# A change to a kernel

A Trainium2 kernel in raw Bass. Each change is traced through the code before it is run; then its result is given, and at the end why.

## The inputs

From the reference program:

~~~python
D_MODEL = 2048
BATCH = 1
SEQ = 256
DEPTH = 1
M_HEADS = 4
M_HEAD_DIM = 256
M_WIDTH = M_HEADS * M_HEAD_DIM
M_CHUNK = 64
M_CONV = 4
A_HEADS = 8
A_HEAD_DIM = 128
A_WIDTH = A_HEADS * A_HEAD_DIM
MOBA_BLOCK = 256
MOBA_TOPK = 3
Q_CHUNK = 16
REL_BUCKETS = 32
REL_MAX_DIST = 128
N_GROUPS = 4
EXP_PER_GROUP = 8
N_EXPERTS = N_GROUPS * EXP_PER_GROUP
TOP_K_IN_GROUP = 2
D_FF_EXPERT = 256
N_BRANCH = 2
RMS_EPS = 1e-6
LN_EPS = 1e-5
IN_COLS = 4 * M_WIDTH + 2 * M_HEADS + 3 * A_WIDTH + N_BRANCH * D_MODEL
kernel_name = 'hybrid_mlstm_moba_hmoe'
_drawn_inputs = setup_inputs
def setup_inputs(seed: int = 0) -> dict:
    key = jax.random.key(seed)
    ks = jax.random.split(key, 20)
    f32 = jnp.float32
    def nrm(k, shape, scale):
        return jax.random.normal(k, shape, f32) * scale
    i_bias = nrm(ks[4], (DEPTH, M_HEADS), 0.1)
    f_bias = jnp.linspace(3.0, 6.0, M_HEADS, dtype=f32)[None, :] + nrm(ks[5], (DEPTH, M_HEADS), 0.1)
    return {
        'x': nrm(ks[0], (BATCH, SEQ, D_MODEL), 1.0),
        'norm1_g': 1.0 + nrm(ks[1], (DEPTH, D_MODEL), 0.02),
        'w_in': nrm(ks[2], (DEPTH, D_MODEL, IN_COLS), D_MODEL ** -0.5),
        'conv_w': nrm(ks[3], (DEPTH, M_CONV, 2 * M_WIDTH), M_CONV ** -0.5),
        'if_bias': jnp.concatenate([i_bias, f_bias], axis=-1),
        'mnorm_g': 1.0 + nrm(ks[6], (DEPTH, M_WIDTH), 0.02),
        'w_branch_m': nrm(ks[7], (DEPTH, M_WIDTH, D_MODEL), M_WIDTH ** -0.5),
        'w_branch_a': nrm(ks[8], (DEPTH, A_WIDTH, D_MODEL), A_WIDTH ** -0.5),
        'w_out': nrm(ks[9], (DEPTH, D_MODEL, D_MODEL), D_MODEL ** -0.5),
        'rel_bias': nrm(ks[10], (REL_BUCKETS, A_HEADS), 0.5),
        'norm2_g': 1.0 + nrm(ks[11], (DEPTH, D_MODEL), 0.02),
        'w_grp': nrm(ks[12], (DEPTH, D_MODEL, N_GROUPS), D_MODEL ** -0.5),
        'b_grp': nrm(ks[13], (DEPTH, N_GROUPS), 0.01),
        'w_exp': nrm(ks[14], (DEPTH, D_MODEL, N_EXPERTS), D_MODEL ** -0.5),
        'b_exp': nrm(ks[15], (DEPTH, N_EXPERTS), 0.01),
        'w1': nrm(ks[16], (DEPTH, N_EXPERTS, D_MODEL, D_FF_EXPERT), D_MODEL ** -0.5),
        'w3': nrm(ks[17], (DEPTH, N_EXPERTS, D_MODEL, D_FF_EXPERT), D_MODEL ** -0.5),
        'w2': nrm(ks[18], (DEPTH, N_EXPERTS, D_FF_EXPERT, D_MODEL), D_FF_EXPERT ** -0.5),
        'final_g': 1.0 + nrm(ks[19], (D_MODEL,), 0.02),
    }
def setup_inputs(seed=0):
    import zlib
    import numpy as np
    out = dict(_drawn_inputs(seed))
    spreads = {}
    factors = {'mnorm_g': 3.285, 'b_grp': 4.928, 'b_exp': 11.581, 'final_g': 8.509, 'norm2_g': 2.76}
    for name, (base, spread) in spreads.items():
        noise = np.random.default_rng([zlib.crc32(name.encode()), seed]).standard_normal(out[name].shape)
        drawn = base * np.exp(spread * noise) if base else spread * noise
        out[name] = __import__('jax').numpy.asarray(drawn.astype(out[name].dtype))
    for name, factor in factors.items():
        out[name] = (out[name] * factor).astype(out[name].dtype)
    return out
~~~

## The kernel

This version passes the check below. Parts that the changes do not touch are left out, as marked.

~~~python
from contextlib import ExitStack, contextmanager
import numpy as np
import concourse.bass as bass
from concourse import mybir
F32 = mybir.dt.float32
F32R = mybir.dt.float32r
I32 = mybir.dt.int32
ALU = mybir.AluOpType
ACT = mybir.ActivationFunctionType
AX = mybir.AxisListType
ds = bass.ds
P = 128
T = 256
TT = T // P
D = 2048
DC = D // P
M_HEADS, M_DIM = 4, 256
M_WIDTH = M_HEADS * M_DIM
# ... lines 19 to 22 left out
GROUPS, PER_GROUP = 4, 8
EXPERTS = GROUPS * PER_GROUP
FF = 256
FC = FF // P
# ... lines 27 to 30 left out
COL_QA = COL_IF + 2 * M_HEADS
# ... lines 32 to 34 left out
HALF_K = DC // 2
# ... lines 36 to 41 left out
UNITS_GATES = 2 * D // UNIT
UNITS_BRANCH = D // UNIT
UNITS_OUT = D // UNIT
# ... lines 45 to 55 left out
GROUPS_OUT = TT * D // 512
REV = 384
G1_ROW, CONV_ROW, MN_ROW = 0, DC, DC + CONV * DC
G2_ROW = MN_ROW + M_WIDTH // P
PARAM_ROWS = G2_ROW + DC
# ... lines 61 to 67 left out
class Steps:
    def __init__(self, eng, sem):
        self.eng, self.sem, self.n, self.loops = eng, sem, 0, []
    def done(self, ins):
        ins.then_inc(self.sem, 1)
        self.n += 1
        value = self.n
        for i, per in self.loops:
            value = i * per + value
        self.eng.wait_ge(self.sem, value)
    @contextmanager
    def loop(self, start, end, per):
        entered = self.n
        with self.eng.Fori(start, end) as i:
            self.n -= start * per
            self.loops.append((i, per))
            yield i
            self.loops.pop()
            assert self.n == entered - start * per + per, (self.n - entered + start * per, per)
        self.n = entered + (end - start) * per
def layer(nc, x, norm1_g, w_in, conv_w, if_bias, mnorm_g, w_branch_m, w_branch_a, w_out, rel_bias,
          norm2_g, w_grp, b_grp, w_exp, b_exp, w1, w3, w2, final_g, onehot, out):
    ctx = ExitStack()
    with ctx:
        place = {"at": 2048, "end": 229 * 1000}
        def sb(name, shape, dt=F32, at=None):
            size = int(np.prod(shape[1:])) * 4
            where = place["at"] if at is None else at
            if at is None:
                place["at"] += (size + 31) // 32 * 32
            assert where + size <= place["end"], (name, where + size)
            return nc.alloc_sbuf_tensor_at(name, shape, dt, offset=where)
        def sem(name):
            return ctx.enter_context(nc.semaphore(name))
        KB = 1024
        AT_TOK = place["at"]
        AT_ACT = AT_TOK + 24 * KB
        AT_WRAW = AT_ACT + 32 * KB
        AT_WSPLIT = AT_WRAW + 32 * KB
        AT_GATES = AT_WSPLIT + 32 * KB
        AT_QK = AT_GATES + 32 * KB
        AT_SMALL = AT_QK + 32 * KB
        place["at"] = AT_SMALL
        tok = sb("tok", [P, 3, TT, M_WIDTH], at=AT_TOK)
        act_split = sb("act_split", [P, DC, 2, T], F32R, at=AT_ACT)
        wraw = sb("wraw", [P, RAW, HALF_K, UNIT], at=AT_WRAW)
        wsplit = sb("wsplit", [P, 2, HALF_K, 2, UNIT], F32R, at=AT_WSPLIT)
        gates = sb("gates", [P, 2 * DC, T], at=AT_GATES)
        xin = sb("xin", [P, TT, D], at=AT_GATES)
        qk = sb("qk", [P, 32, T], at=AT_QK)
        br_split = sb("br_split", [P, DC, 2, T], F32R, at=AT_QK)
# ... lines 119 to 130 stand in the diff
        upto = sb("upto", [P, P])
        before = sb("before", [P, P])
        mask_ts = sb("mask_ts", [P, P])
        mask_st = sb("mask_st", [P, P])
        params = sb("params", [P, PARAM_ROWS])
        g2T = sb("g2T", [P, DC])
        stat = sb("stat", [P, 64])
        power = sb("power", [P, TT])
        AT_PHASE = place["at"]
        pick = sb("pick", [M_HEADS, M_HEADS, P])
        ifb = sb("ifb", [P, 2 * M_HEADS])
        relb = sb("relb", [BUCKETS, A_HEADS])
        ifg = sb("ifg", [P, TT, 2 * M_HEADS])
        lsg = sb("lsg", [P, TT, M_HEADS])
        lst = sb("lst", [P, TT, M_HEADS])
        cum = sb("cum", [P, TT, M_HEADS])
        aa = sb("aa", [P, TT, M_HEADS])
        aaT = negMT = sb("row_by_head", [M_HEADS, T])
        negM = sb("negM", [P, TT, M_HEADS])
        pick_now = sb("pick_now", [M_HEADS, P])
        bn = sb("bn", [P, TT, 6])
        mean_var = sb("mean_var", [P, TT, 2])
        expm = sb("expm", [P, TT, M_HEADS])
# ... lines 154 to 160 left out
        AT_EARLY = AT_CONV + 20 * KB
        param_rows = sb("param_rows", [PARAM_ROWS, P], at=AT_EARLY)
        wif_raw = sb("wif_raw", [P, DC, 2 * M_HEADS], at=AT_EARLY + 512)
        wif = sb("wif", [P, DC, 2, 2 * M_HEADS], F32R, at=AT_EARLY + 1024)
        onehot_s = sb("onehot_s", [BUCKETS, T], at=AT_EARLY + 2048)
        rev = sb("rev", [A_HEADS, REV], at=AT_EARLY + 3072)
        pre = sb("pre", [P, 2, T + CONV - 1], at=AT_CONV + 8 * KB)
        conv = sb("conv", [P, 2, T], at=AT_CONV + 12 * KB)
        csig = sb("csig", [P, 2, T], at=AT_CONV + 16 * KB)
        bsum = sb("bsum", [P, 2, 2, T], at=AT_CONV + 4 * KB)
        osum = sb("osum", [P, TT, UNIT], at=AT_CONV + 8 * KB)
        sqs = sb("sqs", [P, TT, UNIT], at=AT_CONV + 10 * KB)
        x2u = sb("x2u", [P, 2, TT, UNIT], at=AT_CONV + 12 * KB)
        x2T = sb("x2T", [P, 2, 2, T], at=AT_CONV + 16 * KB)
        xsq = sb("xsq", [P, D], at=AT_CONV)
        place["at"] = AT_PHASE
        wrt = sb("wrt", [P, DC, GROUPS + EXPERTS])
        brt = sb("brt", [P, GROUPS + EXPERTS])
        sq2 = sb("sq2", [P, TT, UNITS_OUT])
        lr = sb("lr", [P, TT, GROUPS + EXPERTS])
        iota_e = sb("iota_e", [P, EXPERTS])
        iota_s = sb("iota_s", [P, PAIRS])
        iota_c = sb("iota_c", [P, CHUNKS, SLOTS])
        assert place["at"] - 3 * KB - 256 < AT_CONV, "what is written while w_out streams"
        rt = sb("rt", [P, 5, TT, EXPERTS])
        sc = sb("sc", [P, 12, TT])
        table = sb("table", [P, 6, EXPERTS])
        oh = sb("oh", [P, TT, 2, EXPERTS])
        mk = sb("mk", [P, TT, EXPERTS])
        wt = sb("wt", [P, TT, EXPERTS])
        rank = sb("rank", [P, TT, EXPERTS])
        pos = sb("pos", [P, TT, EXPERTS])
        starts = sb("starts", [P, EXPERTS, CHUNKS])
        starts_i = sb("starts_i", [1, EXPERTS, CHUNKS], I32)
# ... lines 195 to 198 left out
        xe = sb("xe", [P, 2, DC, SLOTS])
        mix = sb("mix", [P, TT, P])
        mixT = sb("mixT", [P, T])
# ... lines 202 to 204 left out
        ys = sb("ys", [P, D])
        ps = ctx.enter_context(nc.psum_tensor("ps", [P, 8, 512], F32))
        rev_dram = nc.dram_tensor("rev_dram", (A_HEADS, REV), F32, kind="Internal").ap()
        x_loaded, par_loaded, consts = sem("x_loaded"), sem("par_loaded"), sem("consts_ready")
        raw_loaded = [sem(f"raw_loaded{i}") for i in range(RAW)]
        rounded, split, used, acc_free = sem("rounded"), sem("split"), sem("used"), sem("acc_free")
        dve_s, act_s, pool_s = sem("dve_step"), sem("act_step"), sem("pool_step")
        squares, normed, turned, hi_ready, bank_free = (sem(n) for n in (
            "squares", "normed", "turned", "hi_ready", "bank_free"))
        param_turned, param_ready, wif_hi, wif_ready = (sem(n) for n in (
            "param_turned", "param_ready", "wif_hi", "wif_ready"))
        rev_summed, rev_ready, rev_stored, flip_loaded = (sem(n) for n in (
            "rev_summed", "rev_ready", "rev_stored", "bias_flipped_loaded"))
        conv_ready, conv_sig = sem("conv_ready"), sem("conv_sigmoid")
        if_summed, absf_ready, expf_ready, onef_ready, lnf_ready, ls_ready, cum_summed, aa_ready = (
            sem(n) for n in ("if_summed", "absf_ready", "expf_ready", "onef_ready", "lnf_ready",
                             "ls_ready", "cum_summed", "aa_ready"))
        aa_turned, aaT_ready, aa_spread, negM_ready, negM_turned, negMT_ready, mt_ready, expm_ready = (
            sem(n) for n in ("aa_turned", "aaT_ready", "aa_spread", "negM_ready", "negM_turned",
                             "negMT_ready", "mt_ready", "expm_ready"))
        o_ready, staged = sem("o_sigmoid_ready"), sem("staged")
        logits, scores, decay_arg, decay_exp = (sem(n) for n in (
            "logits_summed", "scores_summed", "decay_arg", "decay_exp"))
        negmax, prob_exp, prob_ready, scored_ready = (sem(n) for n in (
            "negmax_ready", "prob_exp", "prob_ready", "scored_ready"))
        prob_turned, num_summed, probT_ready, hm_ready, ha_summed, hm_turned, br_hi, br_lo = (
            sem(n) for n in ("prob_turned", "num_summed", "probT_ready", "hm_ready", "ha_summed",
                             "hm_turned", "branch_hi", "branch_lo"))
        root_go, root_done, gate_sig, y_sum, y_hi, y_ready = (sem(n) for n in (
            "root_go", "root_done", "gate_sigmoid", "y_sum", "y_hi", "y_ready"))
        x2_loaded, x2_ready, moe_par, iotas = (sem(n) for n in (
            "x2_loaded", "x2_ready", "expert_params_loaded", "iotas_ready"))
        squares2, x2_turned, x2T_ready, routed, wrt_ready = (sem(n) for n in (
            "squares2", "x2_turned", "x2T_ready", "router_summed", "router_weights_ready"))
        h2hi_ready, h2lo_ready = sem("h2hi_ready"), sem("h2lo_ready")
        gexp_go, gexp_done, mk_ready, rank_summed, sel_ready, xg_summed, xg_act, xg_dve, tab_ready = (
            sem(n) for n in ("group_exp_go", "group_exp_done", "chosen_ready", "rank_summed",
# ... lines 242 to 255 stand in the diff
        wbm_v = w_branch_m.rearrange("(k p) n -> p k n", p=P)
        wba_v = w_branch_a.rearrange("(k p) n -> p k n", p=P)
        x_v = x.rearrange("(t p) d -> p t d", p=P)
        out_v = out.rearrange("(t p) d -> p t d", p=P)
# ... lines 260 to 265 stand in the diff
            eng.wait_ge(tab_ready, 1)
            most = eng.value_load(most_i[0:1, 0:1], min_val=0, max_val=T)
            with eng.If(most < SLOTS + 1):
                experts(1)
# ... lines 270 to 273 left out
        def passes(eng, chunks, steps=None, per=0):
            if chunks == 1:
                yield 0
            elif steps is None:
                with eng.Fori(0, chunks) as c:
                    yield c
            else:
                with steps.loop(0, chunks, per) as c:
# ... lines 282 to 284 left out
        def _(sp):
            sp.dma_start(xin[:], x_v).then_inc(x_loaded, 16)
            def load(slot, src, half):
                if half is not None:
                    sp.wait_ge(split, half + (1 - RAW))
                sp.dma_start(wraw[:, slot], src).then_inc(raw_loaded[slot], 16)
            def pair(col, half):
                for q in range(PAIR_HALVES):
                    load(q, win_v[:, q % 2, :, ds(col + (q // 2) * UNIT, UNIT)],
                         None if half is None else half + q)
            def pairs(start, units, col, unit):
                with sp.Fori(start, units // 2) as i:
                    pair(i * (2 * UNIT) + col, i * PAIR_HALVES + 2 * unit)
            pair(COL_QK, None)
# ... lines 299 to 303 left out
            with sp.Fori(0, UNITS_BRANCH // 2) as i:
# ... lines 305 to 307 left out
            sp.wait_ge(br_lo, M_HEADS + 1)
            sp.dma_start(x2[:], x_v).then_inc(x2_loaded, 16)
            for q in range(PAIR_HALVES):
                load(q, wout_v[:, q // 2, :, (q % 2) * UNIT:(q % 2 + 1) * UNIT], 2 * UNIT_OUT + q)
            with sp.Fori(1, UNITS_OUT // 2) as i:
                for q in range(PAIR_HALVES):
                    load(q, wout_v[:, q % 2, :, ds(i * (2 * UNIT) + (q // 2) * UNIT, UNIT)],
                         i * PAIR_HALVES + 2 * UNIT_OUT + q)
# ... lines 316 to 342 stand in the diff
            for primed in (hm_turned, ha_summed, br_lo, y_sum, y_ready, x2_ready, h_summed, mix_turned, hid_turned,
                           hid_ready, hidT_ready, mixT_ready, y_summed, ys_ready, scattered, added):
                pool.sem_inc(primed, 1)
            for m in (ident, flip, before, mask_ts, mask_st, pick):
# ... lines 347 to 359 left out
            choose(pick, ALU.not_equal, 1.0, 0, [[-1, M_HEADS], [0, P]], 1).then_inc(consts, 1)
            def root(col, n, turn):
                pool.wait_ge(root_go, turn)
                pool.tensor_tensor(stat[:, col:col + n], stat[:, col:col + n], power[:, 0:n], ALU.pow).then_inc(root_done, 1)
            root(2, TT, 1)
            pool.wait_ge(acc_free, UNIT_GATES)
            with steps.loop(0, M_HEADS, 1) as i:
# ... lines 367 to 377 left out
            pool.iota(iota_e[:], pattern=[[1, EXPERTS]], base=-SLOTS, channel_multiplier=0,
# ... lines 379 to 383 left out
            root(22, TT, M_HEADS + 2)
# ... lines 385 to 387 left out
            root(42, TT, M_HEADS + 3)
        @block.scalar
        def _(act):
            steps = Steps(act, act_s)
# ... lines 392 to 396 left out
            act.dma_start(ifb[:], if_bias.partition_broadcast(P)).then_inc(par_loaded, 16)
            act.dma_start(relb[:], rel_bias).then_inc(par_loaded, 16)
            act.dma_start(onehot_s[:], onehot).then_inc(par_loaded, 16)
            act.dma_start(g2T[:], norm2_g.rearrange("(p c) -> p c", c=DC)).then_inc(par_loaded, 16)
            act.wait_ge(x_loaded, 16)
            for t in range(TT):
                act.wait_ge(squares, t)
                act.activation(xsq[:], xin[:, t], ACT.Square, accum_out=stat[:, t:t + 1]).then_inc(squares, 1)
            act.wait_ge(par_loaded, 16 * 9)
            act.activation(wif[:, :, 0], wif_raw[:], ACT.Copy).then_inc(wif_hi, 1)
            def round_half(q, turn, half):
                act.wait_ge(raw_loaded[q % RAW], turn)
                if half is not None:
                    act.wait_ge(used, half - 1)
                act.activation(wsplit[:, q % 2, :, 0], wraw[:, q % RAW], ACT.Copy).then_inc(rounded, 1)
# ... lines 412 to 418 left out
            for g in range(DC // 2):
                act.wait_ge(turned, g + 1)
                for c in range(2):
                    act.activation(act_split[:, 2 * g + c, 0], ps[:, g, c * T:(c + 1) * T], ACT.Copy,
                                   scale=params[:, G1_ROW + 2 * g + c:G1_ROW + 2 * g + c + 1]).then_inc(hi_ready, 1)
# ... lines 424 to 428 left out
            with act.Fori(0, UNITS_QK // 2) as i:
# ... lines 430 to 434 left out
            act.activation(lsg[:], lsg[:], ACT.Exp, scale=-1.0).then_inc(expf_ready, 1)
            act.wait_ge(onef_ready, 1)
            act.activation(lsg[:], lsg[:], ACT.Ln).then_inc(lnf_ready, 1)
            for unit, units in ((UNIT_QKA, UNITS_QKA), (UNIT_VO, UNITS_VO)):
                with act.Fori(0, units // 2) as i:
# ... lines 440 to 443 left out
            with act.Fori(0, UNITS_VA // 2) as i:
# ... lines 445 to 447 left out
            act.activation(expm[:], expm[:], ACT.Exp, scale=-1.0).then_inc(expm_ready, 1)
            with act.Fori(0, M_HEADS) as i:
# ... lines 450 to 455 left out
                for a in range(2):
                    act.wait_ge(negmax, i * 2 + (a + 1))
                    act.activation(prob[:, a, 0:P], ps[:, 4 + a, 0:P], ACT.Exp,
                                   bias=stat[:, 8 + 2 * a:9 + 2 * a], accum_out=stat[:, 12 + 2 * a:13 + 2 * a])
                    act.activation(prob[:, a, P:REV], ps[:, 4 + a, P:REV], ACT.Exp,
                                   bias=stat[:, 9 + 2 * a:10 + 2 * a],
                                   accum_out=stat[:, 13 + 2 * a:14 + 2 * a]).then_inc(prob_exp, 1)
                for q in range(3, 8):
                    ahead(q)
                for a in range(2):
                    act.wait_ge(ha_summed, i * 2 + (a + 2))
                    act.activation(br_split[:, ds(i * 2 + (8 + a), 1), 0], ps[:, 4 + a, 0:T], ACT.Copy).then_inc(br_hi, 1)
                act.wait_ge(hm_turned, i + 2)
                for c in range(2):
                    act.activation(br_split[:, ds(i * 2 + c, 1), 0], ps[:, 6, c * T:(c + 1) * T], ACT.Copy,
                                   scale=params[:, ds(i * 2 + (MN_ROW + c), 1)]).then_inc(br_hi, 1)
# ... lines 472 to 478 left out
            def y_round(n):
                act.wait_ge(y_sum, n + 2)
                act.activation(act_split[:, ds(n * 2, 2), 0], bsum[:, 0], ACT.Copy).then_inc(y_hi, 1)
# ... lines 482 to 488 left out
            with act.Fori(1, UNITS_BRANCH // 2) as i:
# ... lines 490 to 493 left out
            act.dma_start(brt[:, 0:GROUPS], b_grp.partition_broadcast(P)).then_inc(moe_par, 16)
            act.dma_start(brt[:, GROUPS:], b_exp.partition_broadcast(P)).then_inc(moe_par, 16)
            def x2T_copy(u, n):
                act.wait_ge(x2_turned, n + 1)
                act.activation(x2T[:, u], ps[:, u], ACT.Copy).then_inc(x2T_ready, 1)
            def out_unit(i, u, end=False):
# ... lines 500 to 507 left out
                act.activation(x2[:, :, ds(i * (2 * UNIT) + u * UNIT, UNIT)], x2u[:, u], ACT.Copy)
                if not (isinstance(i, int) and n == 0):
                    act.wait_ge(squares2, n)
                for t in range(TT):
                    last = act.activation(sqs[:, t], x2u[:, u, t], ACT.Square, accum_out=sq2[:, t, ds(n, 1)])
# ... lines 513 to 515 left out
            with act.Fori(1, UNITS_OUT // 2 - 1) as i:
# ... lines 517 to 521 left out
            act.wait_ge(root_done, M_HEADS + 2)
            for t in range(TT):
                act.activation(h2n[:, t], x2[:, t], ACT.Copy, scale=stat[:, 22 + t:23 + t])
            for t in range(TT):
                act.activation(h2hi[:, t], x2[:, t], ACT.Copy, scale=stat[:, 22 + t:23 + t]).then_inc(h2hi_ready, 1)
            act.wait_ge(gexp_go, 1)
            for t in range(TT):
                last = act.activation(rt[:, 4, t, 0:GROUPS], lr[:, t, 0:GROUPS], ACT.Exp, bias=sc[:, 1, t:t + 1],
                                      accum_out=sc[:, 2, t:t + 1])
            last.then_inc(gexp_done, 1)
            act.wait_ge(gexp_go, 2)
            act.activation(sc[:, 6], sc[:, 5], ACT.Exp).then_inc(gexp_done, 1)
            for c in range(DC):
# ... lines 535 to 542 stand in the diff
                        s = i * chunks + c
                        for b in range(2):
                            n = s * 2 + b
                            act.wait_ge(h_summed, n + 2)
# ... lines 547 to 563 stand in the diff
            pe.wait_ge(par_loaded, 16 * 9)
            pe.transpose(ps[:, 7, 0:PARAM_ROWS], param_rows[:], ident[0:PARAM_ROWS, 0:PARAM_ROWS]).then_inc(param_turned, 1)
            pe.matmul(ps[0:A_HEADS, 6, 0:T], relb[:], onehot_s[:], start=True, stop=True).then_inc(rev_summed, 1)
            pe.wait_ge(param_ready, 1)
            pe.wait_ge(rev_ready, 1)
            for t in range(TT):
                pe.wait_ge(normed, t + 1)
            for g in range(DC // 2):
# ... lines 572 to 605 left out
            def stage(kind, unit, start, units):
                with pe.Fori(start, units // 2) as i:
                    for q in range(PAIR_HALVES):
                        half(kind, q, i * PAIR_HALVES + (2 * unit + q), i * 2 + (unit + q // 2))
            pe.wait_ge(bank_free, DC)
# ... lines 611 to 614 left out
            for t in range(TT):
                out_if = ps[:, 4, t * 16:(t + 1) * 16]
                for k in range(DC):
                    pe.matmul(out_if, act_split[:, k, 0, t * P:(t + 1) * P], wif[:, k], start=k == 0, stop=False)
                    last = pe.matmul(out_if[:, 0:8], act_split[:, k, 1, t * P:(t + 1) * P], wif[:, k, 0],
                                     start=False, stop=k == DC - 1)
# ... lines 621 to 628 left out
            for t in range(TT):
                last = pe.transpose(ps[0:M_HEADS, 6, t * P:(t + 1) * P], aa[:, t], ident[:])
# ... lines 631 to 633 left out
            for h in range(M_HEADS):
# ... lines 635 to 637 left out
            for t in range(TT):
                last = pe.transpose(ps[0:M_HEADS, 6, t * P:(t + 1) * P], negM[:, t], ident[:])
# ... lines 640 to 642 left out
            with pe.Fori(0, M_HEADS) as i:
# ... lines 644 to 692 left out
            pe.wait_ge(br_lo, M_HEADS + 1)
            with pe.Fori(0, UNITS_BRANCH // 2) as i:
# ... lines 695 to 708 left out
            n_r = GROUPS + EXPERTS
# ... lines 710 to 739 left out
            with pe.Fori(1, UNITS_OUT // 2) as i:
# ... lines 741 to 753 left out
            parts = [part[:].rearrange("p t (q c) -> p t c q", c=DC) for part in (h2hi, h2lo)]
            for c in range(DC):
# ... lines 756 to 761 left out
                last.then_inc(xg_summed, 1)
            def hidden(i, s, b):
                pe.wait_ge(xe_ready, s * 2 + (b + 1))
                pe.wait_ge(w13_loaded[b], i * 32 + 32)
                pe.wait_ge(hid_ready, s * 2 + (b + 1))
                for k in range(DC):
                    for f in range(FC):
                        last = pe.matmul(
                            ps[f * SLOTS:(f + 1) * SLOTS, 0, 0:2 * P].rearrange("p (w f) -> p w f", w=2),
                            xe[:, b, k], w13[b][:, :, k, f * P:(f + 1) * P], start=k == 0, stop=k == DC - 1)
                last.then_inc(h_summed, 1)
            def turn(s, b):
                pe.wait_ge(hidT_ready, s * 2 + (b + 1))
                if b == 0:
                    pe.wait_ge(mixT_ready, s + 1)
                if b == 1:
                    pe.wait_ge(mix_ready, s + 1)
                    for t in range(TT):
                        last = pe.transpose(ps[:, 1, P + t * P:P + (t + 1) * P], mix[:, t], ident[:])
# ... lines 781 to 822 stand in the diff
                    hidden(i, i, 1)
# ... lines 824 to 830 stand in the diff
        def _(dve):
            steps = Steps(dve, dve_s)
            def split_half(q, half_no):
                dve.wait_ge(rounded, half_no + 1)
                dve.tensor_tensor(wsplit[:, q % 2, :, 1], wraw[:, q % RAW], wsplit[:, q % 2, :, 0].bitcast(F32),
# ... lines 836 to 839 left out
            def sum_halves(outs, banks):
                for o, bank in zip(outs, banks):
                    last = dve.tensor_reduce(o, halves_sum(bank), AX.X, ALU.add)
                last.then_inc(acc_free, 1)
            def rms(col, out_col, n, turn):
                dve.tensor_scalar(stat[:, out_col:out_col + n], stat[:, col:col + n], 1.0 / D, RMS_EPS,
                                  ALU.mult, ALU.add).then_inc(root_go, 1)
                dve.wait_ge(root_done, turn)
# ... lines 848 to 851 left out
            for t in range(TT):
                dve.tensor_scalar(xin[:, t], xin[:, t], stat[:, 2 + t:3 + t], None, ALU.mult).then_inc(normed, 1)
# ... lines 854 to 862 left out
            for c in range(DC):
# ... lines 864 to 867 left out
            with steps.loop(0, UNITS_QK // 2, 2 * (CONV - 1)) as i:
                for u in range(2):
# ... lines 870 to 873 left out
                    for j in range(CONV):
                        for b in range(2):
                            tap = params[:, ds(i * 4 + (CONV_ROW + j * DC + 2 * u + b), 1)]
# ... lines 877 to 879 left out
                            else:
                                last = dve.scalar_tensor_tensor(conv[:, b], moved, tap, conv[:, b], ALU.mult, ALU.add)
# ... lines 882 to 889 left out
            steps.done(dve.tensor_reduce(ifg[:], ps[:, 4, 0:32].rearrange("p (t a n) -> p t n a", t=TT, a=2), AX.X, ALU.add))
            steps.done(dve.tensor_tensor(ifg[:], ifg[:], ifb[:].unsqueeze(1).to_broadcast([P, TT, 2 * M_HEADS]), ALU.add))
            dve.scalar_tensor_tensor(lsg[:], ifg[:, :, M_HEADS:], -1.0, ifg[:, :, M_HEADS:], ALU.mult,
                                     ALU.max).then_inc(absf_ready, 1)
            dve.tensor_scalar(lst[:], ifg[:, :, M_HEADS:], 0.0, None, ALU.min)
            dve.wait_ge(expf_ready, 1)
            dve.tensor_scalar(lsg[:], lsg[:], 1.0, None, ALU.add).then_inc(onef_ready, 1)
            dve.wait_ge(lnf_ready, 1)
            dve.tensor_tensor(lst[:], lst[:], lsg[:], ALU.subtract).then_inc(ls_ready, 1)
            with dve.Fori(0, UNITS_QKA // 2) as i:
# ... lines 900 to 907 left out
            dve.tensor_tensor(aa[:], ifg[:, :, 0:M_HEADS], cum[:], ALU.subtract).then_inc(aa_ready, 1)
            tok_f = tok[:].rearrange("p k t n -> p (k t n)")
            def token_stage(unit, units, start_of):
                with dve.Fori(0, units // 2) as i:
# ... lines 912 to 918 left out
            dve.tensor_copy(aaT[:], ps[0:M_HEADS, 6, 0:T]).then_inc(aaT_ready, 1)
# ... lines 920 to 922 left out
            for n in range(2):
                rows = ps[:, 4 + n].rearrange("p (h s) -> p h s", h=2)
                dve.tensor_tensor(prob[:, :, 0:P], rows[:, :, 0:P], mask_2, ALU.add)
                steps.done(dve.tensor_tensor(prob[:, :, P:T], rows[:, :, P:T], mask_2, ALU.add))
                dve.tensor_reduce(negM[:, 0, 2 * n:2 * n + 2], prob[:, :, 0:P], AX.X, ALU.max)
                dve.tensor_reduce(negM[:, 1, 2 * n:2 * n + 2], prob[:, :, P:T], AX.X, ALU.max)
                steps.done(dve.tensor_reduce(stat[:, 50:52], rows[:, :, 0:P], AX.X, ALU.max))
                steps.done(dve.tensor_tensor(negM[:, 1, 2 * n:2 * n + 2], negM[:, 1, 2 * n:2 * n + 2], stat[:, 50:52], ALU.max))
# ... lines 931 to 934 left out
            dve.tensor_copy(negMT[:], ps[0:M_HEADS, 6, 0:T]).then_inc(negMT_ready, 1)
            dve.wait_ge(expm_ready, 1)
            dve.wait_ge(o_ready, 1)
            with steps.loop(0, M_HEADS, 9) as i:
# ... lines 939 to 946 left out
                dve.scalar_tensor_tensor(decay[:, 0:P], ps[:, 7, 0:P], aa[:, 0, ds(i, 1)], mask_st[:], ALU.add, ALU.add)
                dve.tensor_scalar(decay[:, P:T], ps[:, 7, P:T], aa[:, 0, ds(i, 1)], None, ALU.add)
                dve.scalar_tensor_tensor(decay[:, T:REV], ps[:, 7, P:T], aa[:, 1, ds(i, 1)], mask_st[:],
                                         ALU.add, ALU.add).then_inc(decay_arg, 1)
# ... lines 951 to 994 left out
                dve.scalar_tensor_tensor(stat[:, 36:38], stat[:, 52:54], 0.25, mean_var[:, :, 1], ALU.mult,
                                         ALU.add).then_inc(root_go, 1)
                dve.wait_ge(root_done, i + 2)
# ... lines 998 to 1027 left out
            def branch_pair(i):
                for u in range(2):
# ... lines 1030 to 1039 left out
                    dve.wait_ge(gate_sig, M_HEADS)
                    steps.done(dve.tensor_tensor(bsum[:], bsum[:], gates_v[:, :, ds(i * 4 + 2 * u, 2)], ALU.mult))
                    dve.tensor_tensor(bsum[:, 0], bsum[:, 0], bsum[:, 1], ALU.add).then_inc(y_sum, 1)
# ... lines 1043 to 1053 left out
            def out_sums(i, u):
# ... lines 1055 to 1064 left out
                dve.tensor_tensor(x2u[:, u], x2[:, :, ds(i * (2 * UNIT) + u * UNIT, UNIT)], osum[:],
                                  ALU.add).then_inc(x2_ready, 1)
# ... lines 1067 to 1076 left out
            with dve.Fori(1, UNITS_OUT // 2 - 1) as i:
# ... lines 1078 to 1082 left out
            steps.done(dve.tensor_reduce(stat[:, 20:22], sq2[:], AX.X, ALU.add))
            rms(20, 22, TT, M_HEADS + 2)
# ... lines 1085 to 1088 left out
            def first_of(chosen, values, top, n):
# ... lines 1090 to 1092 left out
                steps.done(dve.tensor_reduce(sc[:, FIRST], rt[:, 1, :, 0:n], AX.X, ALU.min))
# ... lines 1094 to 1097 left out
            for u in range(2):
                last = dve.tensor_reduce(
                    unit_sums[:, u].rearrange("p t n -> p (t n)"),
                    ps[:, 2 + u, 0:UNITS_OUT // 2 * TT * n_r].rearrange("p (i n) -> p n i", n=TT * n_r), AX.X, ALU.add)
            steps.done(last)
            for u in range(2):
                for t in range(TT):
                    last = dve.scalar_tensor_tensor(lr[:, t], unit_sums[:, u, t], stat[:, 22 + t:23 + t],
                                                    (brt[:], lr[:, t])[u], ALU.mult, ALU.add)
                steps.done(last)
            g_log, e_log = lr[:, :, 0:GROUPS], lr[:, :, GROUPS:]
            steps.done(dve.tensor_reduce(sc[:, GMAX], g_log, AX.X, ALU.max))
            dve.tensor_scalar(sc[:, GNEG], sc[:, GMAX], -1.0, None, ALU.mult).then_inc(gexp_go, 1)
            first_of(rt[:, 2, :, 0:GROUPS], g_log, GMAX, GROUPS)
            steps.done(dve.tensor_scalar(rt[:, 2, :, 0:GROUPS], rt[:, 2, :, 0:GROUPS], -MASKED, MASKED, ALU.mult, ALU.add))
            for t in range(TT):
                last = dve.tensor_tensor(rt[:, 0, t].rearrange("p (g e) -> p g e", g=GROUPS),
                                         e_log[:, t].rearrange("p (g e) -> p g e", g=GROUPS),
                                         rt[:, 2, t, 0:GROUPS].unsqueeze(2).to_broadcast([P, GROUPS, PER_GROUP]), ALU.add)
            steps.done(last)
            steps.done(dve.tensor_reduce(sc[:, EMAX], rt[:, 0], AX.X, ALU.max))
            first_of(oh[:, :, 0], rt[:, 0], EMAX, EXPERTS)
            steps.done(dve.scalar_tensor_tensor(rt[:, 0], oh[:, :, 0], 2 * MASKED, rt[:, 0], ALU.mult, ALU.add))
            steps.done(dve.tensor_reduce(sc[:, E2MAX], rt[:, 0], AX.X, ALU.max))
            dve.tensor_tensor(sc[:, E_DIFF], sc[:, E2MAX], sc[:, EMAX], ALU.subtract).then_inc(gexp_go, 1)
            first_of(oh[:, :, 1], rt[:, 0], E2MAX, EXPERTS)
            dve.tensor_tensor(mk[:], oh[:, :, 0], oh[:, :, 1], ALU.add).then_inc(mk_ready, 1)
# ... lines 1125 to 1128 left out
            while shift < EXPERTS:
                to = 1 if at != 1 else 2
                dve.tensor_copy(table[:, to, 0:shift], table[:, at, 0:shift])
                steps.done(dve.tensor_tensor(table[:, to, shift:], table[:, at, shift:],
                                             table[:, at, 0:EXPERTS - shift], ALU.add))
                at, shift = to, 2 * shift
            steps.done(dve.tensor_tensor(table[:, 3], table[:, at], table[:, 0], ALU.subtract))
            steps.done(dve.tensor_tensor(pos[:], rank[:], table[:, 3:4].to_broadcast([P, TT, EXPERTS]), ALU.add))
# ... lines 1137 to 1139 left out
            steps.done(dve.tensor_reduce(stat[:, 44:48], rt[:, 0:2].rearrange("p k t e -> p (k t) e"), AX.X, ALU.add))
            for t in range(TT):
                last = dve.tensor_scalar(sel[:, t], iota_s[:], stat[:, 44 + t:45 + t], None, ALU.is_equal)
            steps.done(last)
            for t in range(TT):
                last = dve.scalar_tensor_tensor(sel[:, t], iota_s[:], stat[:, 46 + t:47 + t], sel[:, t].bitcast(F32),
                                                ALU.is_equal, ALU.add)
            last.then_inc(sel_ready, 1)
            dve.wait_ge(gexp_done, 2)
            steps.done(dve.tensor_scalar(sc[:, W_1], sc[:, E_EXP], 1.0, None, ALU.add))
# ... lines 1150 to 1152 left out
            steps.done(dve.tensor_tensor(wt[:], oh[:, :, 0], by_token(W_1, EXPERTS), ALU.mult))
            steps.done(dve.tensor_tensor(rt[:, 3], oh[:, :, 1], by_token(W_2, EXPERTS), ALU.mult))
            dve.tensor_tensor(wt[:], wt[:], rt[:, 3], ALU.add)
            dve.tensor_reduce(stat[:, 35:36], table[:, 0], AX.X, ALU.max)
            for c in range(CHUNKS):
                last = dve.tensor_scalar(starts[:, :, c], table[:, 3], float(c * SLOTS), float(PAIRS), ALU.add, ALU.min)
            steps.done(last)
            dve.tensor_copy(starts_i[:], starts[0:1])
            dve.tensor_copy(most_i[:], stat[0:1, 35:36]).then_inc(tab_ready, 1)
            for c in range(1, DC, 2):
                dve.wait_ge(xg_summed, c + 1)
                dve.tensor_scalar(xg[:, c, 0:PAIRS], ps[:, c % 8], g2T[:, c:c + 1], None, ALU.mult).then_inc(xg_dve, 1)
            dve.wait_ge(xg_act, DC // 2)
            dve.wait_ge(xg_dve, DC // 2)
            steps_x = Steps(dve, dve_x)
            def tokens_in(i, c, s):
                for b in range(2):
                    at = dve.value_load(starts_i[0:1, ds(i * 2 + b, 1), ds(c, 1)], min_val=0, max_val=PAIRS)
                    dve.wait_ge(h_summed, s * 2 + 1)
                    dve.tensor_copy(xe[:, b], xg[:, :, ds(at, SLOTS)]).then_inc(xe_ready, 1)
# ... lines 1173 to 1181 left out
                dve.wait_ge(sg_ready, s * 2 + (b + 1))
                dve.wait_ge(hid_turned, s * 2 + (b + 1))
                steps_x.done(dve.tensor_tensor(hid[:], sg[:], ps[:, 0, 0:P], ALU.mult))
                dve.tensor_tensor(hid[:], hid[:], ps[:, 0, P:2 * P], ALU.mult).then_inc(hid_ready, 1)
            def add(s, groups):
# ... lines 1187 to 1193 stand in the diff
                if chunks > 1:
                    with steps_x.loop(0, EXPERTS // 2, 2 * chunks) as i:
                        with steps_x.loop(0, chunks, 2) as c:
                            s = i * chunks + c
                            tokens_in(i, c, s)
                            for b in range(2):
                                silu(s, b)
                            add(s, range(GROUPS_OUT))
                else:
                    tokens_in(0, 0, 0)
                    for b in range(2):
                        silu(0, b)
                    with steps_x.loop(1, EXPERTS // 2, 2) as i:
                        tokens_in(i, 0, i)
                        silu(i, 0)
# ... lines 1209 to 1223 stand in the diff
    import numpy as _np
    import concourse.bacc as _bacc
    from concourse import mybir as _mybir
    from concourse.bass_utils import run_bass_kernel_spmd as _run
    nc = _bacc.Bacc("TRN2", target_bir_lowering=False, num_devices=1, dynamic_dma_scratch_size=1024)
    arrays, args = {}, []
    for name in _INS + ["onehot"]:
        a = _np.ascontiguousarray(bucket_onehot() if name == "onehot" else inputs[name])
        if name not in ("rel_bias", "final_g", "onehot"):
# ... lines 1233 to 1235 left out
    args.append(nc.dram_tensor("out_0_dram", (T, D), F32, kind="ExternalOutput").ap())
    layer(nc, *args)
    r = _run(nc, [arrays], core_ids=[0])
    return r.results[0]["out_0_dram"].reshape(1, T, D)
~~~

## The check

Each version is built for the chip and then run in the instruction-level simulator with its race detector on. The run must end, and the outputs must be finite and agree with the reference within bounds. A version can fail by a data race, a semaphore race, a deadlock, NaN or inf, wrong values, a read of memory that it has not written, or a refusal by the build. The simulator fills memory that was never written with NaN and refuses most reads of bytes that still belong to an earlier tile.

## Change 1, to the kernel above

~~~diff
--- before.py
+++ after.py
@@ -119,12 +119,13 @@
         x2 = sb("x2", [P, TT, D], at=AT_TOK)
         xg = sb("xg", [P, DC, PAIRS + SLOTS], at=AT_TOK + 16 * KB)
         w13 = [sb("w13_a", [P, 2, DC, FF], at=AT_GATES), sb("w13_b", [P, 2, DC, FF], at=AT_WRAW)]
-        w2s = [sb("w2_a", [P, FC, D], at=AT_GATES + 32 * KB), sb("w2_b", [P, FC, D], at=AT_WRAW + 32 * KB)]
+        w2s = [sb("w2_a", [P, 2, FC, D], at=AT_GATES + 32 * KB), sb("w2_b", [P, 2, FC, D], at=AT_WRAW + 32 * KB)]
         h2n = sb("h2n", [P, TT, D], at=AT_QK + 16 * KB)
         h2lo = sb("h2lo", [P, TT, D], F32R, at=AT_QK + 16 * KB)
         h2hi = sb("h2hi", [P, TT, D], F32R, at=AT_WSPLIT + 16 * KB)
-        fin_g = sb("fin_g", [P, D], at=AT_QK + 16 * KB)
         fin = sb("fin", [P, TT, D], at=AT_TOK + 16 * KB)
+        fin_g = sb("fin_g", [P, D], at=AT_TOK + 32 * KB)
+        x2g = sb("x2g", [P, TT, D], at=AT_GATES)
         ident = sb("ident", [P, P])
         flip = sb("flip", [P, P])
         ones = sb("ones", [P, P])
@@ -242,14 +243,15 @@
                              "selection_ready", "gathered", "gathered_even", "gathered_odd",
                              "table_ready"))
         w13_loaded = [sem("w13a_loaded"), sem("w13b_loaded")]
-        w2_loaded = [sem("w2a_loaded"), sem("w2b_loaded")]
+        w2_loaded = [sem("w2_left_loaded"), sem("w2_right_loaded")]
         xe_ready, h_summed, sg_ready, hid_ready, hid_turned, hidT_ready, y_summed, ys_ready = (
             sem(n) for n in ("xe_ready", "hidden_summed", "hidden_sigmoid", "hid_ready", "hid_turned",
                              "hidT_ready", "ye_summed", "ye_ready"))
         mix_ready, mix_turned, mixT_ready, scattered, added = (sem(n) for n in (
             "mix_ready", "mix_turned", "mixT_ready", "scattered", "added"))
-        fing_loaded, squares3, out_ready, out_stored = (sem(n) for n in (
-            "final_g_loaded", "squares3", "out_ready", "out_stored"))
+        fing_loaded, squares3, final_root, out_stored, x2g_ready = (sem(n) for n in (
+            "final_g_loaded", "squares3", "final_root", "out_stored", "x2g_ready"))
+        out_ready = [sem("out_ready_0"), sem("out_ready_1")]
         dve_x = sem("dve_expert_step")
         win_v = w_in.rearrange("(h k p) n -> p h k n", h=2, p=P)
         wout_v = w_out.rearrange("(h k p) n -> p h k n", h=2, p=P)
@@ -260,6 +262,8 @@
         w1_v = w1.rearrange("e (p c) f -> p e c f", c=DC)
         w3_v = w3.rearrange("e (p c) f -> p e c f", c=DC)
         w2_v = w2.rearrange("e (j p) n -> p e j n", p=P)
+        def group_place(g):
+            return g % 4 // 2, g // 4 * 2 + g % 2
         def halves_sum(bank):
             return bank.rearrange("p (a n) -> p n a", a=2)
         def by_most(eng, experts):
@@ -316,27 +320,36 @@
             def load_hidden(b, e):
                 sp.dma_start(w13[b][:, 0], w1_v[:, e]).then_inc(w13_loaded[b], 16)
                 sp.dma_start(w13[b][:, 1], w3_v[:, e]).then_inc(w13_loaded[b], 16)
-            def load_rows(b, e):
-                sp.dma_start(w2s[b][:], w2_v[:, e]).then_inc(w2_loaded[b], 16)
+            def load_rows(slot, e_of):
+                for h in range(2):
+                    cols = slice(h * (D // 2), (h + 1) * (D // 2))
+                    for b in range(2):
+                        sp.dma_start(w2s[b][:, ds(slot, 1), :, cols].rearrange("p s f n -> p (s f) n"),
+                                     w2_v[:, e_of(b), :, cols]).then_inc(w2_loaded[h], 16)
             sp.wait_ge(y_ready, UNITS_BRANCH + 1)
             load_hidden(0, 0)
-            load_rows(0, 0)
             sp.wait_ge(used, HALVES)
             load_hidden(1, 1)
-            load_rows(1, 1)
+            load_rows(0, lambda b: b)
+            sp.wait_ge(xg_summed, DC)
+            load_rows(1, lambda b: b + 2)
             def experts(chunks):
-                with sp.Fori(0, EXPERTS // 2 - 1) as i:
+                def next_hidden(i):
                     for b in range(2):
                         sp.wait_ge(h_summed, i * (2 * chunks) + (2 * chunks + b))
                         load_hidden(b, ds(i * 2 + (b + 2), 1))
-                    sp.wait_ge(y_summed, i * chunks + (chunks + 1))
-                    for b in range(2):
-                        load_rows(b, ds(i * 2 + (b + 2), 1))
+                next_hidden(0)
+                with sp.Fori(1, EXPERTS // 2 - 1) as i:
+                    next_hidden(i)
+                    sp.wait_ge(y_summed, i * (2 * chunks) + 1)
+                    load_rows((i + 1) % 2, lambda b: ds(i * 2 + (b + 2), 1))
             by_most(sp, experts)
-            for t in range(TT):
-                sp.wait_ge(out_ready, t + 1)
-                sp.dma_start(out_v[:, t], fin[:, t]).then_inc(out_stored, 16)
-            sp.wait_ge(out_stored, 16 * TT)
+            for h in range(2):
+                for t in range(TT):
+                    cols = slice(h * (D // 2), (h + 1) * (D // 2))
+                    sp.wait_ge(out_ready[t], h + 1)
+                    sp.dma_start(out_v[:, t, cols], fin[:, t, cols]).then_inc(out_stored, 16)
+            sp.wait_ge(out_stored, 16 * 2 * TT)
         @block.gpsimd
         def _(pool):
             steps = Steps(pool, pool_s)
@@ -535,8 +548,6 @@
                 if c % 2 == 0:
                     act.wait_ge(xg_summed, c + 1)
                     act.activation(xg[:, c, 0:PAIRS], ps[:, c % 8], ACT.Copy, scale=g2T[:, c:c + 1]).then_inc(xg_act, 1)
-            act.wait_ge(xg_summed, DC)
-            act.dma_start(fin_g[:], final_g.partition_broadcast(P)).then_inc(fing_loaded, 16)
             def experts(chunks):
                 with act.Fori(0, EXPERTS // 2) as i:
                     with passes(act, chunks) as c:
@@ -547,17 +558,31 @@
                             act.wait_ge(hid_ready, n + 1)
                             act.activation(sg[:], ps[:, 0, 0:P], ACT.Sigmoid).then_inc(sg_ready, 1)
                             act.wait_ge(hid_turned, n + 2)
-                            act.wait_ge(y_summed, s + 1)
+                            act.wait_ge(y_summed, s * 2 + 1)
                             act.activation(hidT[:, b], ps[:, 1, 0:P], ACT.Copy).then_inc(hidT_ready, 1)
                         act.wait_ge(mix_turned, s + 2)
                         act.wait_ge(scattered, s * GROUPS_OUT + 1)
                         act.activation(mixT[:], ps[:, 1, P:3 * P], ACT.Copy).then_inc(mixT_ready, 1)
-                        act.wait_ge(y_summed, s + 2)
-                        act.activation(ys[:], ps[:, 2:6].rearrange("p a n -> p (a n)"), ACT.Copy).then_inc(ys_ready, 1)
-                act.wait_ge(added, EXPERTS // 2 * chunks * GROUPS_OUT + 1)
+                        for h in range(2):
+                            act.wait_ge(y_summed, s * 2 + (h + 2))
+                            act.activation(ys[:, h * (D // 2):(h + 1) * (D // 2)],
+                                           ps[:, 2 + 2 * h:4 + 2 * h].rearrange("p a n -> p (a n)"),
+                                           ACT.Copy).then_inc(ys_ready, 1)
+                act.wait_ge(xe_ready, EXPERTS * chunks)
+                act.dma_start(fin_g[:], final_g.partition_broadcast(P)).then_inc(fing_loaded, 16)
+                for g in range(GROUPS_OUT):
+                    t, n = group_place(g)
+                    act.wait_ge(added, (EXPERTS // 2 * chunks - 1) * GROUPS_OUT + g + 2)
+                    cols = slice(n * 512, (n + 1) * 512)
+                    act.activation(fin[:, t, cols], x2[:, t, cols], ACT.Square,
+                                   accum_out=sq2[:, t, n:n + 1]).then_inc(squares3, 1)
             by_most(act, experts)
-            for t in range(TT):
-                act.activation(fin[:, t], x2[:, t], ACT.Square, accum_out=stat[:, 40 + t:41 + t]).then_inc(squares3, 1)
+            act.wait_ge(root_done, M_HEADS + 3)
+            act.wait_ge(x2g_ready, GROUPS_OUT)
+            act.wait_ge(squares3, GROUPS_OUT)
+            for h in range(2):
+                cols = slice(h * (D // 2), (h + 1) * (D // 2))
+                act.activation(fin[:, 0, cols], x2g[:, 0, cols], ACT.Copy, scale=stat[:, 42:43]).then_inc(out_ready[0], 1)
         @block.tensor
         def _(pe):
             pe.wait_ge(consts, 1)
@@ -781,42 +806,47 @@
                     last.then_inc(mix_turned, 1)
                 pe.wait_ge(hid_ready, s * 2 + (b + 2))
                 pe.transpose(ps[:, 1, 0:P], hid[:], ident[:]).then_inc(hid_turned, 1)
-            def rows(i, s):
+            def rows(i, s, slot):
                 pe.wait_ge(hidT_ready, s * 2 + 3)
-                for b in range(2):
-                    pe.wait_ge(w2_loaded[b], i * 16 + 16)
-                pe.wait_ge(ys_ready, s + 1)
+                pe.wait_ge(ys_ready, s * 2 + 1)
                 for n in range(4):
+                    if n % 2 == 0:
+                        pe.wait_ge(w2_loaded[n // 2], i * 32 + 32)
                     for f in range(FC):
                         for b in range(2):
                             last = pe.matmul(ps[b * SLOTS:(b + 1) * SLOTS, 2 + n],
                                              hidT[:, b, f * SLOTS:(f + 1) * SLOTS],
-                                             w2s[b][:, f, n * 512:(n + 1) * 512], start=f == 0, stop=f == FC - 1)
-                last.then_inc(y_summed, 1)
+                                             w2s[b][:, slot, f, n * 512:(n + 1) * 512],
+                                             start=f == 0, stop=f == FC - 1)
+                    if n % 2 == 1:
+                        last.then_inc(y_summed, 1)
             def scatter(s, groups):
                 for g in groups:
-                    if g == 0:
-                        pe.wait_ge(ys_ready, s + 2)
+                    if g % 4 == 0:
+                        pe.wait_ge(ys_ready, s * 2 + (g // 4 + 2))
                         pe.wait_ge(mixT_ready, s + 2)
                     pe.wait_ge(added, s * GROUPS_OUT + max(1, g))
-                    pe.matmul(ps[:, 6 + g % 2], mixT[:, g // 4 * P:(g // 4 + 1) * P],
-                              ys[:, g % 4 * 512:(g % 4 + 1) * 512], start=True, stop=True).then_inc(scattered, 1)
+                    t, n = group_place(g)
+                    pe.matmul(ps[:, 6 + g % 2], mixT[:, t * P:(t + 1) * P],
+                              ys[:, n * 512:(n + 1) * 512], start=True, stop=True).then_inc(scattered, 1)
             def experts(chunks):
                 if chunks > 1:
-                    with pe.Fori(0, EXPERTS // 2) as i:
-                        with pe.Fori(0, chunks) as c:
-                            s = i * chunks + c
-                            for b in range(2):
-                                hidden(i, s, b)
-                                turn(s, b)
-                            rows(i, s)
-                            scatter(s, range(GROUPS_OUT))
+                    with pe.Fori(0, EXPERTS // 4) as j:
+                        for slot in range(2):
+                            i = j * 2 + slot
+                            with pe.Fori(0, chunks) as c:
+                                s = i * chunks + c
+                                for b in range(2):
+                                    hidden(i, s, b)
+                                    turn(s, b)
+                                rows(i, s, slot)
+                                scatter(s, range(GROUPS_OUT))
                     return
                 for b in range(2):
                     hidden(0, 0, b)
                     turn(0, b)
-                rows(0, 0)
-                with pe.Fori(1, EXPERTS // 2) as i:
+                rows(0, 0, 0)
+                def pair(i, slot):
                     hidden(i, i, 0)
                     scatter(i - 1, (0, 1, 2))
                     turn(i, 0)
@@ -824,7 +854,11 @@
                     scatter(i - 1, (3, 4, 5))
                     turn(i, 1)
                     scatter(i - 1, (6, 7))
-                    rows(i, i)
+                    rows(i, i, slot)
+                with pe.Fori(0, EXPERTS // 4 - 1) as j:
+                    pair(j * 2 + 1, 1)
+                    pair(j * 2 + 2, 0)
+                pair(EXPERTS // 2 - 1, 1)
                 scatter(EXPERTS // 2 - 1, range(GROUPS_OUT))
             by_most(pe, experts)
         @block.vector
@@ -1187,7 +1221,8 @@
                 for g in groups:
                     dve.wait_ge(scattered, s * GROUPS_OUT + (g + 2))
                     dve.wait_ge(added, s * GROUPS_OUT + 1)
-                    cols = x2[:, g // 4, g % 4 * 512:(g % 4 + 1) * 512]
+                    t, n = group_place(g)
+                    cols = x2[:, t, n * 512:(n + 1) * 512]
                     dve.tensor_tensor(cols, cols, ps[:, 6 + g % 2], ALU.add).then_inc(added, 1)
             def experts(chunks):
                 steps_x.n = 0
@@ -1209,15 +1244,30 @@
                         add(i - 1, (0, 1, 2))
                         silu(i, 1)
                         add(i - 1, (3, 4, 5, 6, 7))
-                    add(EXPERTS // 2 - 1, range(GROUPS_OUT))
-                dve.wait_ge(added, EXPERTS // 2 * chunks * GROUPS_OUT + 1)
+                    for g in range(GROUPS_OUT):
+                        add(EXPERTS // 2 - 1, (g,))
+                        if g > 0:
+                            gained(chunks, g - 1)
+                if chunks > 1:
+                    for g in range(GROUPS_OUT - 1):
+                        gained(chunks, g)
+                gained(chunks, GROUPS_OUT - 1)
+            def gained(chunks, g):
+                if g == 0:
+                    dve.wait_ge(fing_loaded, 16)
+                dve.wait_ge(added, (EXPERTS // 2 * chunks - 1) * GROUPS_OUT + g + 2)
+                t, n = group_place(g)
+                cols = slice(n * 512, (n + 1) * 512)
+                dve.tensor_tensor(x2g[:, t, cols], x2[:, t, cols], fin_g[:, cols], ALU.mult).then_inc(x2g_ready, 1)
             by_most(dve, experts)
-            dve.wait_ge(squares3, TT)
+            dve.wait_ge(squares3, GROUPS_OUT)
+            steps_f = Steps(dve, final_root)
+            steps_f.done(dve.tensor_reduce(stat[:, 40:42], sq2[:, :, 0:4], AX.X, ALU.add))
             rms(40, 42, TT, M_HEADS + 3)
-            dve.wait_ge(fing_loaded, 16)
-            for t in range(TT):
-                dve.scalar_tensor_tensor(fin[:, t], x2[:, t], stat[:, 42 + t:43 + t], fin_g[:], ALU.mult,
-                                         ALU.mult).then_inc(out_ready, 1)
+            dve.wait_ge(x2g_ready, GROUPS_OUT)
+            for h in range(2):
+                cols = slice(h * (D // 2), (h + 1) * (D // 2))
+                dve.tensor_scalar(fin[:, 1, cols], x2g[:, 1, cols], stat[:, 43:44], None, ALU.mult).then_inc(out_ready[1], 1)
 _INS = ["x", "norm1_g", "w_in", "conv_w", "if_bias", "mnorm_g", "w_branch_m", "w_branch_a", "w_out", "rel_bias",
         "norm2_g", "w_grp", "b_grp", "w_exp", "b_exp", "w1", "w3", "w2", "final_g"]
 def kernel(**inputs):
~~~

### Trace

1. Hunks in order.
- Layout: `w2s[b]` grows to `[P, 2, FC, D]`, `fin_g` moves to AT_TOK+32K, and `x2g` is new at AT_GATES.
- Semaphores: `w2_loaded` is now indexed by column half. `final_root`, `x2g_ready` and two `out_ready` are new.
- `group_place` gives the token tile and column block of a group.
- SP: `load_rows(slot, e_of)` issues four DMAs, the loads of pair i+1 wait on `y_summed`, and output is stored by halves.
- ACT: `ys` is copied in halves. The `fin_g` load, the final squares into `sq2` and the scaling of t=0 move or are new.
- PE: `rows` gets a slot and signals `y_summed` twice. `scatter` uses the new order, and pairs are unrolled by two.
- DVE: `add` uses the new order, `gained` fills `x2g`, then a reduce of `sq2` and the scaling of t=1 follow.

2. Placement, relative to AT_TOK. WRAW is +56K, WSPLIT +88K, GATES +120K, QK +152K and SMALL +184K. One `w2s` slot is 2*2048*4 = 16K, so two are 32K. `w2_a` covers +152K..+184K and ends exactly at AT_SMALL. `w2_b` covers +88K..+120K and ends at GATES. Neither crosses a neighbour's start.

3. Does slot 1 overwrite live data? `w2_a` slot 1 lies on `h2n`/`h2lo` (+168K) and `w2_b` slot 1 on `h2hi` (+104K). `sp.wait_ge(xg_summed, DC)` stands before `load_rows(1, ...)`. The selection matmuls that read both parts signal `xg_summed` through `last.then_inc(xg_summed, 1)`, once per c, 16 in all. Slot 0 waits for `used` at HALVES, after the last `wsplit` read. Closed.

4. `fin_g` at +32K..+40K and `fin` at +16K..+32K lie inside `xg`. ACT issues the load and the squares after `act.wait_ge(xe_ready, EXPERTS * chunks)`. Each `xe` copy adds one and reads `xg`, and the total is 32*chunks, so the last `xg` read is done. Closed.

5. `x2g` lies on `w13_a`. `gained` for g=0 waits for `added` at (16*chunks-1)*8+2, which is the last pass's first add. That add waited for `scattered` of the last pass, which PE issues after the last `hidden`. The Trainium skill's TensorE page says that MATMULs complete in program order, so the `w13_a` reads are over. Closed.

6. `ys` halves. `y_summed` and `ys_ready` are primed to 1. Pass s=0: `rows` needs `ys_ready` 1, then makes `y_summed` 2 after banks 2,3 and 3 after banks 4,5. ACT waits for 2 (h=0), reads banks 2,3, then waits for 3 and reads 4,5. At s=1, `rows` needs `ys_ready` 3. The last pass with chunks=1, s=15, needs 31, then ACT waits for 32 and 33. PE writes banks 4,5 while ACT reads 2,3, so banks differ. `scatter` for g=0 waits for `ys_ready` s*2+2, and for g=4 s*2+3. Closed.

7. Group order: g=0..3 give (0,0),(0,1),(1,0),(1,1), and g=4..7 give (0,2),(0,3),(1,2),(1,3). PE, DVE and ACT use the same function, and groups 0..3 need only the left half of `ys`. Closed.

8. PE pairs: j=0..6 gives i=1..14 with slots 1,0,..., then `pair(15, 1)`. `next_hidden(0)` and i=1..14 load experts 2..31. `load_rows` for i=1 writes slot 0 with pair 2, and i=14 writes slot 1 with pair 15. Slots agree. SP at i=1 waits for `y_summed` 3, set when rows(0) ends, so slot 0 is free. At i=7 (chunks=1) it waits for 15, reached after rows(6). No wait cycle appears.

9. Do the counts of `w2_loaded[h]` identify which pair has landed? Each `load_rows` adds 16 for b=0 and 16 for b=1 on `w2_loaded[h]`. PE waits with `pe.wait_ge(w2_loaded[n // 2], i * 32 + 32)`. Pair 0 waits for 32.

10. Startup. SP issues slot 0 (pair 0), waits only for `xg_summed` at DC, and issues slot 1 (pair 1) on the same two semaphores. Nothing on SP waits for `w2_loaded`, and `xg_summed` comes from matmuls that do not depend on w2. So four DMAs can be in flight on `w2_loaded[0]`: two of pair 0 and two of pair 1. PE's wait for 32 comes later than `xg_summed`, in rows(0). For example, 12+12 increments of pair 0 and 8 of pair 1 make 32 while parts of pair 0 have not landed.

11. Does the queue close that? All are on SP. The Trainium skill's DMA page says that completion is not FIFO per issuing engine, that a DMA is spread over up to 16 engines finishing independently, and that two DMAs in flight sharing one semaphore let the wait pass early. Queue order therefore does not close it.

12. A middle trip, i=7, chunks=1. SP waits for `y_summed` 15, which shows rows(6) finished, then loads pair 8. Pair 7's load was issued one trip earlier, and its only consumer, rows(7), has not run. The wait for 7*32+32 = 256 can be met by pair 8's increments. At the last load, i=14, pair 15 joins pair 14 in the same way; PE waits for 480 in rows(14). The overlap recurs in every trip. Before the change, `load_rows` waited for the `y_summed` of the rows that had consumed the earlier load, so only one load per semaphore was outstanding.

13. `w13_loaded[b]` takes two DMAs but PE waits for both, and the next pair waits for `h_summed` behind that wait. `out_stored` waits for the full 64. These close.

14. Tail. `sq2` columns 0..3 receive the four blocks per token. DVE waits for `squares3` 8 before the reduce, and `steps_f` orders the reduce before `rms`. ACT and DVE rewrite `fin` only after `squares3` 8. `out_ready[t]` is counted by a single engine each. `gained` waits for `fing_loaded`, whose DMA ACT issues before it needs any last-pass add. No deadlock.

15. Support for `(i + 1) % 2` on a loop register is in no printed line, and no verdict rests on it. The one fault found is that `w2_loaded` is shared by two outstanding pair loads, met first at rows(0). The forecast is a semaphore race; stale w2 data would be the consequence of the same fault.

Verdict before the run: it fails with a semaphore race (chance of passing: 15 in 100).

### Result

The version failed with a semaphore race.

~~~text
SemaphoreRace: PE (I-3481) waits for semaphore $191 w2_left_loaded >= 32, which can be met by SP (I-449) (incremented it to 16), SP (I-450) (incremented it to 32) and also by SP (I-454) (incremented it to 48), SP (I-455) (incremented it to 64): on hardware the wait may pass after either.
~~~

## Trying a fix

Step 10 found this fault. `w2_left_loaded` ($191) reaches 32 through SP's I-449 and I-450 (pair 0), but I-454 and I-455 (pair 1) also feed it. One semaphore per slot and half is needed; SP must then be unrolled by two, since a register cannot choose a semaphore.

~~~diff
--- before.py
+++ after.py
@@ -244,5 +244,5 @@
                              "table_ready"))
         w13_loaded = [sem("w13a_loaded"), sem("w13b_loaded")]
-        w2_loaded = [sem("w2_left_loaded"), sem("w2_right_loaded")]
+        w2_loaded = [[sem(f"w2_{side}{slot}_loaded") for side in ("left", "right")] for slot in range(2)]
         xe_ready, h_summed, sg_ready, hid_ready, hid_turned, hidT_ready, y_summed, ys_ready = (
             sem(n) for n in ("xe_ready", "hidden_summed", "hidden_sigmoid", "hid_ready", "hid_turned",
@@ -326,5 +326,5 @@
                     for b in range(2):
                         sp.dma_start(w2s[b][:, ds(slot, 1), :, cols].rearrange("p s f n -> p (s f) n"),
-                                     w2_v[:, e_of(b), :, cols]).then_inc(w2_loaded[h], 16)
+                                     w2_v[:, e_of(b), :, cols]).then_inc(w2_loaded[slot][h], 16)
             sp.wait_ge(y_ready, UNITS_BRANCH + 1)
             load_hidden(0, 0)
@@ -340,8 +340,10 @@
                         load_hidden(b, ds(i * 2 + (b + 2), 1))
                 next_hidden(0)
-                with sp.Fori(1, EXPERTS // 2 - 1) as i:
-                    next_hidden(i)
-                    sp.wait_ge(y_summed, i * (2 * chunks) + 1)
-                    load_rows((i + 1) % 2, lambda b: ds(i * 2 + (b + 2), 1))
+                with sp.Fori(0, EXPERTS // 4 - 1) as j:
+                    for slot in range(2):
+                        i = j * 2 + (slot + 1)
+                        next_hidden(i)
+                        sp.wait_ge(y_summed, i * (2 * chunks) + 1)
+                        load_rows(slot, lambda b: ds(i * 2 + (b + 2), 1))
             by_most(sp, experts)
             for h in range(2):
@@ -812,5 +814,5 @@
                 for n in range(4):
                     if n % 2 == 0:
-                        pe.wait_ge(w2_loaded[n // 2], i * 32 + 32)
+                        pe.wait_ge(w2_loaded[slot][n // 2], i * 16 + (32 - 16 * slot))
                     for f in range(FC):
                         for b in range(2):
~~~

Each slot and half now has its own count. Pair i waits for 32*(i//2+1): 32 for pairs 0 and 1, 256 for pair 15. A slot's next load follows `y_summed` of the rows that waited for its last one, so increments cannot mix. SP's j from 0 to 6 still gives i from 1 to 14. The risks are two more semaphores, the nested index expressions, and a tail fault that this race hid. Chance of passing: 84 in 100.

The patched version passed the check.

The pass bears out the cause in the simulator; the patched version was not run on a chip. The patch cures the fault and gives up no overlap: pair 1's rows are still fetched while pair 0's may be in flight. "One semaphore per slot and half is needed" is too strong, since an SP wait for the slot 0 loads before `load_rows(1, ...)`, with a like wait in every trip, would also do, at the cost of that overlap.

## Why change 1 failed

The rule is in the Trainium skill's DMA page: completion is not FIFO per issuing engine, and two DMAs in flight that share a semaphore can let a wait pass early. A chip would be harmed, since the matmuls could read w2 bytes not yet landed. The starting kernel also reused a semaphore per `b`, but its next `load_rows` followed a `y_summed` wait, which showed that `rows` had consumed the earlier load.

The trace in hindsight. Steps 9 to 12 decided it, and they hold. The message shows only the first of the waits; the later thresholds of step 12, 256 and 480, recount correctly. Step 15's doubt about `(i + 1) % 2` on a loop register did not stop the build, since the failure came with instruction ids from a built program. The patched version no longer uses it, and no run showed its values. The patched version keeps the layouts, the halves of `ys`, the group order and the tail that steps 2 to 7 and 14 describe, and it passed with them.

To carry over. When a change adds a second buffer slot so that a load can be issued before the previous one is consumed, check every increment that can reach a waited semaphore but that the wait does not count. It must be ordered after the wait, or after the increments that the wait counted; otherwise the later load needs its own semaphore. Loads that one wait counts in full may share a semaphore, as the `b=0` and `b=1` loads of one pair and half do here. DMAs issued from one queue need not complete in issue order.
